# A change to a kernel

A Trainium2 kernel in Tile. Each change is traced through the code before it is run; then its result is given, and at the end why.

## The inputs

From the reference program:

~~~python
D_MODEL = 1024
BATCH = 1
SEQ = 1024
DEPTH = 1
N_MIXERS = 2
D_FF = 4 * D_MODEL
EPS = 1e-6
GLA_HEADS = 4
GLA_DK = D_MODEL // 2
GLA_DV = D_MODEL
GLA_HEAD_K = GLA_DK // GLA_HEADS
GLA_HEAD_V = GLA_DV // GLA_HEADS
GLA_GATE_RANK = 16
GLA_GATE_NORM = 16.0
GLA_CHUNK = 64
GLA_IN = 2 * GLA_DK + 2 * GLA_DV + GLA_GATE_RANK
FOX_HEADS = 16
FOX_HEAD_DIM = D_MODEL // FOX_HEADS
FOX_BLOCK = 128
FOX_IN = 3 * D_MODEL + FOX_HEADS + D_MODEL
kernel_name = "gla_fox_interleaved_hybrid"
_drawn_inputs = setup_inputs
def setup_inputs(seed: int = 0) -> dict:
    key = jax.random.key(seed)
    ks = jax.random.split(key, 24)
    f32 = jnp.float32
    nrm = lambda k, shape, fan_in: jax.random.normal(k, shape, f32) * (fan_in ** -0.5)
    gain = lambda k, n: 1.0 + 0.05 * jax.random.normal(k, (n,), f32)
    return {
        "x": jax.random.normal(ks[0], (BATCH, SEQ, D_MODEL), f32),
        "l0_norm_mix": gain(ks[1], D_MODEL),
        "l0_w_in": nrm(ks[2], (D_MODEL, GLA_IN), D_MODEL),
        "l0_w_gk_up": nrm(ks[3], (GLA_GATE_RANK, GLA_DK), GLA_GATE_RANK),
        "l0_b_gk": 0.1 * jax.random.normal(ks[4], (GLA_DK,), f32),
        "l0_g_onorm": gain(ks[5], GLA_HEAD_V),
        "l0_w_out": nrm(ks[6], (GLA_DV, D_MODEL), GLA_DV),
        "l0_norm_ffn": gain(ks[7], D_MODEL),
        "l0_w_ff1": nrm(ks[8], (D_MODEL, D_FF), D_MODEL),
        "l0_w_ff2": nrm(ks[9], (D_FF, D_MODEL), D_FF),
        "l1_norm_mix": gain(ks[10], D_MODEL),
        "l1_w_in": nrm(ks[11], (D_MODEL, FOX_IN), D_MODEL),
        "l1_b_f": jax.random.uniform(ks[12], (FOX_HEADS,), f32, 1.0, 5.0),
        "l1_g_q": gain(ks[13], FOX_HEAD_DIM),
        "l1_g_k": gain(ks[14], FOX_HEAD_DIM),
        "l1_w_out": nrm(ks[15], (D_MODEL, D_MODEL), D_MODEL),
        "l1_norm_ffn": gain(ks[16], D_MODEL),
        "l1_w_ff1": nrm(ks[17], (D_MODEL, D_FF), D_MODEL),
        "l1_w_ff2": nrm(ks[18], (D_FF, D_MODEL), D_FF),
        "final_norm": gain(ks[19], D_MODEL),
    }
def setup_inputs(seed=0):
    import zlib
    import numpy as np
    out = dict(_drawn_inputs(seed))
    spreads = {}
    factors = {}
    for name, (base, spread) in spreads.items():
        noise = np.random.default_rng([zlib.crc32(name.encode()), seed]).standard_normal(out[name].shape)
        drawn = base * np.exp(spread * noise) if base else spread * noise
        out[name] = __import__('jax').numpy.asarray(drawn.astype(out[name].dtype))
    for name, factor in factors.items():
        out[name] = (out[name] * factor).astype(out[name].dtype)
    return out
~~~

## The kernel

This version passes the check below.

~~~python
from contextlib import ExitStack
import concourse.bass as bass
import concourse.tile as tile
from concourse import mybir
from concourse._compat import with_exitstack
from concourse.masks import make_identity
F32 = mybir.dt.float32
F32R = mybir.dt.float32r
BF16 = mybir.dt.bfloat16
U16 = mybir.dt.uint16
I32 = mybir.dt.int32
AF = mybir.ActivationFunctionType
ALU = mybir.AluOpType
P = 128
T = 1024
D = 1024
KT = D // P
TT = T // P
H = 4
DV = 256
FF = 4096
NF = FF // P
EPS = 1e-6
GN = 1.0 / 16.0
QS = 128.0 ** -0.5
MID = 63
LEVELS = (64, 32, 16, 8, 4, 2, 1)
RANGE = 960.0
def order_after(tc, inst, other):
    tc.add_manual_dep(
        inst.ins, other.ins.name,
        mybir.DependencyInfo(mybir.DependencyClass.Sync, mybir.DependencyReason.DATA),
        reason="memory of the earlier phase",
    )
def pairs(a, b, span=None):
    n, m = span or len(a), len(b)
    i = j = 0
    while i < len(a) or j < m:
        if j * n <= i * m and j < m or i == len(a):
            b[j]()
            j += 1
        else:
            a[i]()
            i += 1
@with_exitstack
def hybrid_trunk(ctx: ExitStack, tc: tile.TileContext, x, xT, w_head, w_r, w_gk, w_up,
                 w_out, w_ff1, w_ff2, vecs, g_fin, out):
    nc = tc.nc
    act, dve, pe, pool = nc.scalar, nc.vector, nc.tensor, nc.gpsimd
    sb = ctx.enter_context(tc.tile_pool(name="sb", bufs=1))
    ps = ctx.enter_context(tc.tile_pool(name="ps", bufs=1, space=bass.MemoryType.PSUM))
    act.preload_act_table_set("natural_log_exp_and_others")
    BUFS = dict(big=4, raw=2, w8=3, v8=2, qk=5, og=8, L=2, t4=3, at=1, t2=2, c4=2,
                S=1, Shl=1, on=2, wup=1, st=8, mm=5, gl=3)
    SHAPE = dict(big=[P, 8, 512], raw=[P, 1024], w8=[P, 2, 1024], v8=[P, 2, 1024], qk=[P, 1024],
                 og=[P, 1024], L=[P, 2, 512], t4=[P, 2, 512], at=[P, 512], t2=[P, 512],
                 c4=[P, 1024], S=[P, DV], Shl=[P, 2, DV], on=[P, DV], wup=[P, 512], st=[P, 8],
                 mm=[P, 512], gl=[P, 512])
    count = [0]
    def new(tag, dtype=F32):
        count[0] += 1
        pool_ = ps if tag in ("mm", "gl") else sb
        return pool_.tile(SHAPE[tag], dtype, tag=tag, bufs=BUFS[tag], name=f"{tag}{count[0]}")
    def f32(ap):
        return ap.bitcast(F32)
    def flat(ap):
        return ap.rearrange("p a b -> p (a b)")
    def mm(o, w, m, start, stop):
        pe.matmul(o, w, m, start=start, stop=stop)
    def mm3(o, whi, wlo, mhi, mlo, start, stop):
        mm(o, whi, mhi, start, False)
        mm(o, whi, mlo, False, False)
        mm(o, wlo, mhi, False, stop)
    def split(hi, lo, src):
        act.activation(hi, src, AF.Copy)
        dve.tensor_tensor(lo, src, f32(hi), op=ALU.subtract)
    vec = sb.tile([P, 30], F32, name="vec")
    nc.scalar.dma_start(vec[:, 0:22], vecs)
    g_mix, b_gk, g_on, g_ffn = vec[:, 0:8], vec[:, 8:12], vec[:, 12:14], vec[:, 14:22]
    one, eps, nb_gk = vec[:, 22:23], vec[:, 23:24], vec[:, 24:28]
    pool.memset(one, 1.0)
    pool.memset(eps, EPS)
    pool.tensor_scalar(nb_gk, b_gk, -1.0, None, op0=ALU.mult)
    ident = sb.tile([P, P], F32, name="ident")
    make_identity(nc, ident)
    ones = sb.tile([P, P], F32, name="ones")
    pool.memset(ones, 1.0)
    cmask = sb.tile([P, 1, P], F32, name="cmask")
    pool.memset(cmask, 1.0)
    pool.affine_select(cmask[:, 0, :], cmask[:, 0, :], [[1, P]], ALU.is_ge, 0.0, base=0, channel_multiplier=-1)
    top = sb.tile([P, 8 * H], F32, name="top")
    def rstd_of(y, ss, n, cnt):
        st = new("st")
        a, t = st[:, 0:n], new("st")[:, 0:n]
        act.activation(y, ss, AF.Ln, scale=1.0 / cnt, bias=eps)
        act.activation(y, y, AF.Exp, scale=-0.5)
        dve.tensor_scalar(a, ss, 1.0 / cnt, EPS, op0=ALU.mult, op1=ALU.add)
        dve.tensor_tensor(t, y, y, op=ALU.mult)
        dve.scalar_tensor_tensor(t, t, -0.5, a, op0=ALU.mult, op1=ALU.mult)
        dve.scalar_tensor_tensor(y, t, 1.5, y, op0=ALU.add, op1=ALU.mult)
    def bc(ap, shape):
        return ap.to_broadcast(shape)
    def unit(src, tag="w8", cuts=1):
        raw = new("raw")
        hl = new(tag, F32R)
        with tc.high_priority():
            n = 1024 // cuts
            for c in range(cuts):
                cs = slice(c * n, (c + 1) * n)
                nc.sync.dma_start(raw[:, cs], src[:, cs])
                split(hl[:, 0, cs], hl[:, 1, cs], raw[:, cs])
        return hl
    def run(general):
        stat = {n: sb.tile([P, w], F32, tag=n, bufs=1, name=f"{n}{int(general)}")
                for n, w in dict(ss1=8, rstd1=8, ss2=8, rstd2=8, ss3=16, rstd3=8).items()}
        ss1, rstd1, ss2, rstd2, ss3, rstd3 = (stat[n] for n in ("ss1", "rstd1", "ss2", "rstd2", "ss3", "rstd3"))
        xs = [[new("big", F32R) for hl in range(2)] for hf in range(2)]
        def X(hf, hl, kt):
            return xs[hf][hl][:, kt, :]
        def xtok(t, hl, kt):
            return xs[t // 4][hl][:, kt, (t % 4) * P:(t % 4) * P + P]
        def load_x(kt):
            raw = new("og")
            g = g_mix[:, kt:kt + 1]
            for hf in range(2):
                r = raw[:, hf * 512:(hf + 1) * 512]
                if kt == 0:
                    nc.scalar.dma_start(r, xT[kt * P:(kt + 1) * P, hf * 512:(hf + 1) * 512])
                elif hf == 0:
                    nc.scalar.dma_start(raw, xT[kt * P:(kt + 1) * P, :])
                dve.tensor_scalar(X(hf, 0, kt), r, g, None, op0=ALU.mult)
                dve.scalar_tensor_tensor(X(hf, 1, kt), r, g, f32(X(hf, 0, kt)), op0=ALU.mult, op1=ALU.subtract)
        pq = [new("mm") for _ in range(2)]
        pk = [new("mm") for _ in range(2)]
        pv = [new("mm")] + [new("gl") for _ in range(3)]
        u = None
        for kt in range(KT):
            if kt % 2 == 0:
                u = unit(w_head[0, kt // 2], cuts=2 if kt == 0 else 1)
            load_x(kt)
            w = [u[:, hl, (kt % 2) * 512:(kt % 2) * 512 + 512] for hl in range(2)]
            st, sp = kt == 0, kt == KT - 1
            for hf in range(2):
                for o, c0 in ((pq, 0), (pk, P)):
                    mm3(o[hf], w[0][:, c0:c0 + P], w[1][:, c0:c0 + P], X(hf, 0, kt), X(hf, 1, kt), st, sp)
                for t in range(4 * hf, 4 * hf + 4):
                    o = pv[t // 2][:, (t % 2) * DV:(t % 2) * DV + DV]
                    mm3(o, xtok(t, 0, kt), xtok(t, 1, kt), w[0][:, 256:512], w[1][:, 256:512],
                        st and t % 2 == 0, sp and t % 2 == 1)
        for t in range(TT):
            xr = new("og")
            nc.sync.dma_start(xr, x[t * P:(t + 1) * P, :])
            act.activation(xr, xr, AF.Square, accum_out=ss1[:, t:t + 1])
        rstd_of(rstd1, ss1, 8, D)
        rbc = new("c4")
        for hf in range(2):
            dg = new("t2")
            pb = new("mm")
            for c in range(4):
                cs = slice(c * P, c * P + P)
                dve.tensor_scalar(dg[:, cs], ident, rstd1[:, hf * 4 + c:hf * 4 + c + 1], None, op0=ALU.mult)
                mm(pb[:, cs], ones, dg[:, cs], True, True)
            act.activation(rbc[:, hf * 512:(hf + 1) * 512], pb, AF.Copy)
        def half(hf):
            return slice(hf * 512, hf * 512 + 512)
        def evac_q(dst, hf, p_, scale):
            if scale is None:
                dve.tensor_tensor(dst[:, half(hf)], p_, rbc[:, half(hf)], op=ALU.mult)
            else:
                dve.scalar_tensor_tensor(dst[:, half(hf)], p_, scale, rbc[:, half(hf)], op0=ALU.mult, op1=ALU.mult)
        def evac_v(v8, t, p_):
            c = t % 4
            dst = [v8[:, hl, c * DV:(c + 1) * DV] for hl in range(2)]
            act.activation(dst[0], p_, AF.Copy, scale=rstd1[:, t:t + 1])
            dve.scalar_tensor_tensor(dst[1], p_, rstd1[:, t:t + 1], f32(dst[0]), op0=ALU.mult, op1=ALU.subtract)
        q, k, A, v, og = {}, {}, {}, {}, {}
        q[0], k[0] = new("qk"), new("qk")
        for hf in range(2):
            evac_q(q[0], hf, pq[hf], QS)
            evac_q(k[0], hf, pk[hf], None)
        for hf in range(2):
            v[0, hf] = new("v8", F32R)
            for t in range(4 * hf, 4 * hf + 4):
                evac_v(v[0, hf], t, pv[t // 2][:, (t % 2) * DV:(t % 2) * DV + DV])
        wgr = new("og")
        nc.sync.dma_start(wgr[:, 0:128], w_gk)
        wgs = new("og", F32R)
        wgr3 = wgr[:, 0:128].rearrange("p (k r) -> p k r", r=16)
        wgs5 = wgs.rearrange("p (k g b r) -> p k g b r", k=8, g=4, b=2)
        for g in range(4):
            split(wgs5[:, :, g, 0, :], wgs5[:, :, g, 1, :], wgr3)
        wur = new("og")
        for g in range(8):
            nc.sync.dma_start(wur[g * 16:(g + 1) * 16, 0:512], w_up)
        wus = new("wup", F32R)
        act.activation(wus, wur[:, 0:512], AF.Copy)
        for r0 in (32, 96):
            rs = slice(r0, r0 + 32)
            dve.tensor_tensor(wus[rs, :], wur[rs, 0:512], f32(wus[rs, :]), op=ALU.subtract)
        gk = new("c4", F32R)
        for hf in range(2):
            pg = new("mm")
            for kt in range(KT):
                for hl in range(2):
                    mm(pg, wgs[:, kt * P:(kt + 1) * P], X(hf, hl, kt), kt == 0 and hl == 0, kt == KT - 1 and hl == 1)
            tg = new("t2")
            dve.tensor_tensor(tg, pg, rbc[:, half(hf)], op=ALU.mult)
            act.activation(gk[:, half(hf)], tg, AF.Copy)
            dve.tensor_tensor(gk[64:128, half(hf)], tg[64:128, :], f32(gk[64:128, half(hf)]), op=ALU.subtract)
        ops = {}
        state = {}
        def gate(h, hf):
            if hf == 0:
                A[h] = new("qk")
            zp = new("gl")
            mm(zp, wus[:, h * P:(h + 1) * P], gk[:, half(hf)], True, True)
            l, r = new("t2"), new("t2")
            act.activation(l, zp, AF.Abs, bias=b_gk[:, h:h + 1])
            act.activation(l, l, AF.Exp, scale=-1.0)
            act.activation(l, l, AF.Ln, bias=one)
            act.activation(r, zp, AF.Relu, scale=-1.0, bias=nb_gk[:, h:h + 1])
            dve.tensor_tensor(r, r, l, op=ALU.add)
            ah = A[h][:, half(hf)]
            for c in range(4):
                cs = slice(c * P, c * P + P)
                dve.tensor_tensor_scan(ah[:, cs], ones, r[:, cs], 0.0, op0=ALU.mult, op1=ALU.add)
        def chunks(ap):
            return ap.rearrange("p (c t) -> p c t", t=P)
        def prep_fast(h, hf):
            a = chunks(A[h][:, half(hf)])
            L = new("L")
            lq, lk = L[:, 0, :], L[:, 1, :]
            dve.tensor_tensor(chunks(lq), a, bc(a[:, :, MID:MID + 1], [P, 4, P]), op=ALU.subtract)
            act.activation(lk, lq, AF.Exp, scale=GN)
            act.activation(lq, lq, AF.Exp, scale=-GN)
            e = state[h, hf] = new("st")
            e3 = e.rearrange("p (b c) -> p b c", b=2)
            act.activation(e3[:, 0, :].unsqueeze(2), a[:, :, MID:MID + 1], AF.Exp, scale=-GN)
            pool.tensor_copy(e3[:, 1, :].unsqueeze(2), chunks(lq)[:, :, P - 1:P])
            pool.tensor_copy(top[:, 8 * h + 4 * hf:8 * h + 4 * hf + 4].unsqueeze(2), a[:, :, P - 1:P])
            dve.tensor_tensor(lq, lq, q[h][:, half(hf)], op=ALU.mult)
            dve.tensor_tensor(lk, lk, k[h][:, half(hf)], op=ALU.mult)
            dp = new("gl")
            for c in range(4):
                cs = slice(c * P, c * P + P)
                mm(dp[:, cs], lk[:, cs], lq[:, cs], True, True)
            at = new("at")
            dve.tensor_tensor(chunks(at), chunks(dp), bc(cmask, [P, 4, P]), op=ALU.mult)
            finish_prep(h, hf, at, lq, lk)
        def finish_prep(h, hf, at, lq, lk):
            ah, qb, kd = (new("t4", F32R) for _ in range(3))
            split(ah[:, 0, :], ah[:, 1, :], at)
            split(qb[:, 0, :], qb[:, 1, :], lq)
            kp = new("gl")
            for c in range(4):
                cs = slice(c * P, c * P + P)
                pe.transpose(kp[:, cs], lk[:, cs], ident)
            split(kd[:, 0, :], kd[:, 1, :], kp)
            ops[h, hf] = ah, qb, kd
        def prep_general(h, hf):
            a = A[h][:, half(hf)]
            qh, kh = q[h][:, half(hf)], k[h][:, half(hf)]
            at = new("at")
            pool.memset(at, 0.0)
            dp = new("gl")
            for c in range(4):
                cs = slice(c * P, c * P + P)
                mm(dp[:, cs], kh[:, cs], qh[:, cs], True, True)
            dve.copy_predicated(chunks(at), bc(ident.bitcast(I32).unsqueeze(1), [P, 4, P]), chunks(dp))
            for s in LEVELS:
                nb = 64 // s
                L = new("L")
                lq, lk = L[:, 0, :], L[:, 1, :]
                a3 = a.rearrange("p (n t) -> p n t", t=2 * s)
                d3 = lq.rearrange("p (n t) -> p n t", t=2 * s)
                q3 = qh.rearrange("p (n t) -> p n t", t=2 * s)
                dve.tensor_tensor(d3, a3, bc(a3[:, :, s - 1:s], [P, 4 * nb, 2 * s]), op=ALU.subtract)
                act.activation(d3[:, :, s:], d3[:, :, s:], AF.Exp, scale=-GN)
                act.activation(d3[:, :, :s], d3[:, :, :s], AF.Exp, scale=GN)
                dve.tensor_tensor(lk, lq, kh, op=ALU.mult)
                dve.tensor_tensor(d3[:, :, s:], d3[:, :, s:], q3[:, :, s:], op=ALU.mult)
                lp = new("gl")
                for c in range(4):
                    mm(lp[:, c * 64:(c + 1) * 64], lk[:, c * P:(c + 1) * P], d3[:, c * nb:(c + 1) * nb, s:], True, True)
                a4 = at.rearrange("p (c n t) -> p c n t", c=4, t=2 * s)[:, :, :, s:]
                m4 = bc(level_mask[s].bitcast(U16).rearrange("p o (n t) -> p o n t", t=s), [P, 4, nb, s])
                dve.copy_predicated(a4, m4, lp[:, 0:256].rearrange("p (c n t) -> p c n t", c=4, t=s))
            L = new("L")
            lq, lk = L[:, 0, :], L[:, 1, :]
            act.activation(lq, a, AF.Exp, scale=-GN)
            e = state[h, hf] = new("st")
            e3 = e.rearrange("p (b c) -> p b c", b=2)
            pool.memset(e3[:, 0, :], 1.0)
            pool.tensor_copy(e3[:, 1, :].unsqueeze(2), chunks(lq)[:, :, P - 1:P])
            dve.tensor_tensor(lq, lq, qh, op=ALU.mult)
            dve.tensor_tensor(chunks(lk), chunks(a), bc(chunks(a)[:, :, P - 1:P], [P, 4, P]), op=ALU.subtract)
            act.activation(lk, lk, AF.Exp, scale=GN)
            dve.tensor_tensor(lk, lk, kh, op=ALU.mult)
            finish_prep(h, hf, at, lq, lk)
        def chunk(h, c):
            hf, cc = c // 4, c % 4
            (ah, qb, kd), v8 = ops[h, hf], v[h, hf]
            ks = slice(cc * P, cc * P + P)
            vs = slice(cc * DV, cc * DV + DV)
            o_, s_ = new("gl"), None
            o = o_[:, 0:DV]
            if c > 0:
                S = state[h, "S"]
                mm3(o, qb[:, 0, ks], qb[:, 1, ks], S[:, 0, :], S[:, 1, :], True, False)
            mm3(o, ah[:, 0, ks], ah[:, 1, ks], v8[:, 0, vs], v8[:, 1, vs], c == 0, True)
            if c < TT - 1:
                s_ = o_[:, DV:2 * DV]
                mm3(s_, kd[:, 0, ks], kd[:, 1, ks], v8[:, 0, vs], v8[:, 1, vs], True, True)
                e = state[h, hf].rearrange("p (b c) -> p b c", b=2)
                if general:
                    g_here, g_next = e[:, 1, cc:cc + 1], None
                else:
                    en = state[h, (c + 1) // 4].rearrange("p (b c) -> p b c", b=2)
                    g_here, g_next = state.get((h, "g")), new("st")[:, 0:1]
                    pool.tensor_tensor(g_next, e[:, 1, cc:cc + 1], en[:, 0, (c + 1) % 4:(c + 1) % 4 + 1], op=ALU.mult)
                    state[h, "g"] = g_next
                if c == 0:
                    state[h, "Z"] = new("S")
                    dve.tensor_copy(state[h, "Z"], s_)
                else:
                    dve.scalar_tensor_tensor(state[h, "Z"], state[h, "Z"], g_here, s_, op0=ALU.mult, op1=ALU.add)
                S = state[h, "S"] = new("Shl", F32R)
                Z = state[h, "Z"]
                if general:
                    split(S[:, 0, :], S[:, 1, :], Z)
                else:
                    act.activation(S[:, 0, :], Z, AF.Copy, scale=g_next)
                    dve.scalar_tensor_tensor(S[:, 1, :], Z, g_next, f32(S[:, 0, :]), op0=ALU.mult, op1=ALU.subtract)
            if c == 0:
                og[2 * h], og[2 * h + 1] = new("og"), new("og")
            ss = new("st")
            on = new("on")
            act.activation(on, o, AF.Square, accum_out=ss[:, 0:1])
            rstd_of(ss[:, 1:2], ss[:, 0:1], 1, DV)
            act.activation(on, o, AF.Copy, scale=ss[:, 1:2])
            tp = new("gl")
            for j in range(2):
                pe.transpose(tp[:, j * P:(j + 1) * P], on[:, j * P:(j + 1) * P], ident)
            for j in range(2):
                act.activation(og[2 * h + j][:, c * P:(c + 1) * P], tp[:, j * P:(j + 1) * P], AF.Copy,
                               scale=g_on[:, j:j + 1])
        prep = prep_general if general else prep_fast
        def gla_steps(h):
            res = [lambda hf=hf: gate(h, hf) for hf in range(2)]
            if not general:
                res += [lambda hf=hf: prep(h, hf) for hf in range(2)]
            for hf in range(2):
                if general:
                    res.append(lambda hf=hf: prep(h, hf))
                res += [lambda c=c: chunk(h, c) for c in range(4 * hf, 4 * hf + 4)]
            return res
        def proj(u, hf):
            p_ = new("mm")
            for kt in range(KT):
                ws = slice(kt * P, (kt + 1) * P)
                mm3(p_, u[:, 0, ws], u[:, 1, ws], X(hf, 0, kt), X(hf, 1, kt), kt == 0, kt == KT - 1)
            return p_
        def q_steps(h):
            box = {}
            def go(which, hf):
                if hf == 0:
                    box["u"] = unit(w_head[h, which])
                    (q, k)[which][h] = new("qk")
                evac_q((q, k)[which][h], hf, proj(box["u"], hf), (QS, None)[which])
            return [lambda w=w, hf=hf: go(w, hf) for w in range(2) for hf in range(2)]
        def v_steps(h):
            box = {}
            def go(t):
                if t == 0:
                    box["u"] = [unit(w_head[h, 2]), unit(w_head[h, 3])]
                if t % 4 == 0:
                    v[h, t // 4] = new("v8", F32R)
                p_ = new("mm")
                for kt in range(KT):
                    u = box["u"][kt // 4]
                    ws = slice((kt % 4) * DV, (kt % 4 + 1) * DV)
                    mm3(p_[:, 0:DV], xtok(t, 0, kt), xtok(t, 1, kt), u[:, 0, ws], u[:, 1, ws], kt == 0, kt == KT - 1)
                evac_v(v[h, t // 4], t, p_[:, 0:DV])
            return [lambda t=t: go(t) for t in range(TT)]
        def r_steps(h):
            box = {}
            def go(j, hf):
                if hf == 0:
                    box[j] = unit(w_r[2 * h + j])
                rr, e = new("t2"), new("t2")
                dve.tensor_tensor(rr, proj(box[j], hf), rbc[:, half(hf)], op=ALU.mult)
                act.activation(e, rr, AF.Exp, scale=-1.0)
                act.activation(e, e, AF.Ln, bias=one)
                act.activation(e, e, AF.Exp, scale=-1.0)
                dve.tensor_tensor(rr, rr, e, op=ALU.mult)
                o = og[2 * h + j][:, half(hf)]
                box["last"] = dve.tensor_tensor(o, o, rr, op=ALU.mult)
                return box["last"]
            return [lambda j=j, hf=hf: go(j, hf) for hf in range(2) for j in range(2)]
        pairs(gla_steps(0), q_steps(1) + v_steps(1))
        pairs(gla_steps(1), q_steps(2) + r_steps(0) + v_steps(2))
        pairs(gla_steps(2), q_steps(3) + r_steps(1) + v_steps(3))
        pairs(gla_steps(3), r_steps(2))
        last = [f() for f in r_steps(3)][1]
        ogs = [[new("big", F32R) for hl in range(2)] for hf in range(2)]
        for hf in range(2):
            for i in range(8):
                split(ogs[hf][0][:, i, :], ogs[hf][1][:, i, :], og[i][:, half(hf)])
        x1 = {}
        wtags = ["w8", "w8", "w8", "v8", "v8"]
        wn = [0]
        def unit2(src):
            wn[0] += 1
            return unit(src, wtags[(wn[0] - 1) % 5])
        def out_proj(hf, dh, units):
            for c in range(4):
                t = hf * 4 + c
                if t not in x1:
                    x1[t] = new("qk") if t < 5 else flat(new("L" if t < 7 else "t4"))
                    order_after(tc, nc.sync.dma_start(x1[t], x[t * P:(t + 1) * P, :]), last)
                p_ = new("mm")
                ks = slice(c * P, c * P + P)
                for kt in range(KT):
                    u = units[kt // 2]
                    ws = slice((kt % 2) * 512, (kt % 2) * 512 + 512)
                    mm3(p_, ogs[hf][0][:, kt, ks], ogs[hf][1][:, kt, ks], u[:, 0, ws], u[:, 1, ws],
                        kt == 0, kt == KT - 1)
                xd = x1[t][:, half(dh)]
                dve.tensor_tensor(xd, p_, xd, op=ALU.add)
        x1t = {}
        def X1(hf, hl, kt):
            if hf == 0:
                return x1t[0, hl, kt // 2][:, half(kt % 2)]
            return x1t[1, hl][:, kt, :]
        def norm2(hf):
            xn = []
            for c in range(4):
                t = hf * 4 + c
                xt = flat(new("t4")) if c < 2 else new("c4")
                act.activation(xt, x1[t], AF.Square, accum_out=ss2[:, t:t + 1])
                rstd_of(rstd2[:, t:t + 1], ss2[:, t:t + 1], 1, D)
                dve.tensor_scalar(xt, x1[t], rstd2[:, t:t + 1], None, op0=ALU.mult)
                xn.append(xt)
            for kt in range(KT):
                if hf == 0 and kt % 2 == 0:
                    x1t[0, 0, kt // 2], x1t[0, 1, kt // 2] = new("og", F32R), new("og", F32R)
                elif hf == 1 and kt == 0:
                    x1t[1, 0], x1t[1, 1] = new("big", F32R), new("big", F32R)
                p_ = new("gl")
                for c in range(4):
                    pe.transpose(p_[:, c * P:(c + 1) * P], xn[c][:, kt * P:(kt + 1) * P], ident)
                hi, lo = X1(hf, 0, kt), X1(hf, 1, kt)
                act.activation(hi, p_, AF.Copy, scale=g_ffn[:, kt:kt + 1])
                dve.scalar_tensor_tensor(lo, p_, g_ffn[:, kt:kt + 1], f32(hi), op0=ALU.mult, op1=ALU.subtract)
        wo0 = [unit2(w_out[i]) for i in range(4)]
        out_proj(0, 0, wo0)
        wo1 = [unit2(w_out[4 + i]) for i in range(4)]
        out_proj(0, 1, wo1)
        norm2(0)
        out_proj(1, 1, wo1)
        wo0 = [unit2(w_out[i]) for i in range(4)]
        out_proj(1, 0, wo0)
        norm2(1)
        gfin = None
        NB = NF // 2
        for b in range(NB):
            u1 = [unit2(w_ff1[2 * b + f]) for f in range(2)]
            a = new("big", F32R).rearrange("p (f l h) t -> p f l h t", f=2, l=2)
            for hf in range(2):
                for f in range(2):
                    p_ = new("mm")
                    for kt in range(KT):
                        ws = slice(kt * P, (kt + 1) * P)
                        mm3(p_, u1[f][:, 0, ws], u1[f][:, 1, ws], X1(hf, 0, kt), X1(hf, 1, kt), kt == 0, kt == KT - 1)
                    r = new("t2" if (2 * hf + f) % 3 != 2 else "at")
                    act.activation(r, p_, AF.Relu)
                    dve.tensor_tensor(r, r, r, op=ALU.mult)
                    split(a[:, f, 0, hf, :], a[:, f, 1, hf, :], r)
            u2 = [unit2(w_ff2[2 * b + f]) for f in range(2)]
            if b == NB - 1:
                gfin = new("c4")
                nc.sync.dma_start(gfin, g_fin)
            for t in range(TT):
                ks = slice((t % 4) * P, (t % 4) * P + P)
                y = flat(new("t4")) if b == NB - 1 else None
                for dh in range(2):
                    p_ = new("mm")
                    for f in range(2):
                        mm3(p_, a[:, f, 0, t // 4, ks], a[:, f, 1, t // 4, ks],
                            u2[f][:, 0, half(dh)], u2[f][:, 1, half(dh)], f == 0, f == 1)
                    xd = x1[t][:, half(dh)]
                    dve.tensor_tensor(xd, p_, xd, op=ALU.add)
                    if b == NB - 1:
                        act.activation(y[:, half(dh)], xd, AF.Square, accum_out=ss3[:, 2 * t + dh:2 * t + dh + 1])
                if b == NB - 1:
                    ss = ss3[:, 2 * t:2 * t + 1]
                    dve.tensor_tensor(ss, ss, ss3[:, 2 * t + 1:2 * t + 2], op=ALU.add)
                    rstd_of(rstd3[:, t:t + 1], ss, 1, D)
                    for dh in range(2):
                        dve.scalar_tensor_tensor(y[:, half(dh)], x1[t][:, half(dh)], rstd3[:, t:t + 1],
                                                 gfin[:, half(dh)], op0=ALU.mult, op1=ALU.mult)
                        nc.sync.dma_start(out[t * P:(t + 1) * P, half(dh)], y[:, half(dh)])
    run(False)
    over = new("st")
    dve.tensor_reduce(over[:, 0:1], top, axis=mybir.AxisListType.X, op=ALU.max)
    dve.tensor_scalar(over[:, 1:2], over[:, 0:1], RANGE, None, op0=ALU.is_gt)
    pf = new("gl")
    mm(pf[:, 0:1], ones, over[:, 1:2], True, True)
    flag = sb.tile([P, 1], I32, name="flag")
    dve.tensor_copy(flag, pf[:, 0:1])
    go_general = nc.values_load(flag[0:1, 0:1], min_val=0, max_val=P)
    with tc.If(go_general > 0):
        level_mask = {}
        masks = new("on").bitcast(BF16)
        pool.memset(masks, 1.0)
        for n, s in enumerate(LEVELS):
            nb = 64 // s
            m = masks[:, n * 64:(n + 1) * 64].unsqueeze(1)
            mv = m.rearrange("p o (b t) -> p (o b) t", t=s)
            pool.affine_select(mv, mv, [[-2 * s, nb], [0, s]], ALU.is_ge, 0.0, base=0, channel_multiplier=1)
            pool.affine_select(mv, mv, [[2 * s, nb], [0, s]], ALU.is_ge, 0.0, base=s - 1, channel_multiplier=-1)
            level_mask[s] = m
        run(True)
def lay_out(inputs):
    import numpy as np
    def f(name):
        return np.asarray(inputs[name])
    x = f("x").reshape(T, D)
    w_in = f("l0_w_in")
    wq, wk, wv, wr, wg = (w_in[:, a:b] for a, b in ((0, 512), (512, 1024), (1024, 2048), (2048, 3072), (3072, 3088)))
    def stat(w):
        return w.reshape(KT, P, -1).transpose(1, 0, 2)
    w_head = np.empty((H, 4, P, 1024), np.float32)
    h0 = np.concatenate([wq[:, :P], wk[:, :P], wv[:, :DV]], axis=1)
    w_head[0] = h0.reshape(4, 2, P, 512).transpose(0, 2, 1, 3).reshape(4, P, 1024)
    for h in range(1, H):
        w_head[h, 0] = stat(wq[:, h * P:(h + 1) * P]).reshape(P, 1024)
        w_head[h, 1] = stat(wk[:, h * P:(h + 1) * P]).reshape(P, 1024)
        w_head[h, 2:] = wv[:, h * DV:(h + 1) * DV].reshape(2, 4, P, DV).transpose(0, 2, 1, 3).reshape(2, P, 1024)
    w_r = wr.reshape(KT, P, 8, P).transpose(2, 1, 0, 3).reshape(8, P, 1024)
    w_out = f("l0_w_out").reshape(4, 2, P, 2, 512).transpose(3, 0, 2, 1, 4).reshape(8, P, 1024)
    w_ff1 = f("l0_w_ff1").reshape(KT, P, NF, P).transpose(2, 1, 0, 3).reshape(NF, P, 1024)
    w_ff2 = f("l0_w_ff2").reshape(NF, P, 1024)
    vecs = np.concatenate([f("l0_norm_mix").reshape(8, P).T, f("l0_b_gk").reshape(4, P).T,
                           f("l0_g_onorm").reshape(2, P).T, f("l0_norm_ffn").reshape(8, P).T], axis=1)
    arrays = dict(
        x=x, xT=x.T, w_head=w_head, w_r=w_r, w_gk=stat(wg).reshape(P, 128), w_up=f("l0_w_gk_up"),
        w_out=w_out, w_ff1=w_ff1, w_ff2=w_ff2, vecs=vecs,
        g_fin=np.broadcast_to(f("final_norm").reshape(1, D), (P, D)),
    )
    return {n: np.ascontiguousarray(a) for n, a in arrays.items()}
def kernel(**inputs):
    import concourse.bacc as bacc
    from concourse.bass_utils import run_bass_kernel_spmd
    arrays = lay_out(inputs)
    nc = bacc.Bacc("TRN2", target_bir_lowering=False, num_devices=1)
    args = {n: nc.dram_tensor(f"in_{n}", a.shape, mybir.dt.from_np(a.dtype), kind="ExternalInput").ap()
            for n, a in arrays.items()}
    args["out"] = nc.dram_tensor("out_y", (T, D), F32, kind="ExternalOutput").ap()
    with tile.TileContext(nc) as tc:
        hybrid_trunk(tc, **args)
    r = run_bass_kernel_spmd(nc, [{f"in_{n}": a for n, a in arrays.items()}], core_ids=[0])
    return r.results[0]["out_y"].reshape(1, T, D)
~~~

## The check

Each version is built for the chip and then run in the instruction-level simulator with its race detector on. The run must end, and the outputs must be finite and agree with the reference within bounds. A version can fail by a data race, a semaphore race, a deadlock, NaN or inf, wrong values, a read of memory that it has not written, or a refusal by the build. The simulator fills memory that was never written with NaN and refuses most reads of bytes that still belong to an earlier tile. Tile gives a tile its slot at its first write; tiles of one tag take their slots in the order in which the code first writes them, while other ready work may be reordered; a deadlock over slots is found when the kernel is built.

## Change 1, to the kernel above

~~~diff
--- before.py
+++ after.py
@@ -50,10 +50,10 @@
     sb = ctx.enter_context(tc.tile_pool(name="sb", bufs=1))
     ps = ctx.enter_context(tc.tile_pool(name="ps", bufs=1, space=bass.MemoryType.PSUM))
     act.preload_act_table_set("natural_log_exp_and_others")
-    BUFS = dict(big=4, raw=2, w8=3, v8=2, qk=5, og=8, L=2, t4=3, at=1, t2=2, c4=2,
-                S=1, Shl=1, on=2, wup=1, st=8, mm=5, gl=3)
+    BUFS = dict(big=4, raw=2, w8=3, v8=2, qk=5, og=8, L=2, t4=3, at=1, t2=1, c4=2,
+                S=1, Shl=1, on=2, wup=1, st=8, mm=4, gl=4)
     SHAPE = dict(big=[P, 8, 512], raw=[P, 1024], w8=[P, 2, 1024], v8=[P, 2, 1024], qk=[P, 1024],
-                 og=[P, 1024], L=[P, 2, 512], t4=[P, 2, 512], at=[P, 512], t2=[P, 512],
+                 og=[P, 1024], L=[P, 2, 512], t4=[P, 2, 512], at=[P, 512], t2=[P, 2, 512],
                  c4=[P, 1024], S=[P, DV], Shl=[P, 2, DV], on=[P, DV], wup=[P, 512], st=[P, 8],
                  mm=[P, 512], gl=[P, 512])
     count = [0]
@@ -90,13 +90,15 @@
     pool.affine_select(cmask[:, 0, :], cmask[:, 0, :], [[1, P]], ALU.is_ge, 0.0, base=0, channel_multiplier=-1)
     top = sb.tile([P, 8 * H], F32, name="top")
     def rstd_of(y, ss, n, cnt):
-        st = new("st")
-        a, t = st[:, 0:n], new("st")[:, 0:n]
+        m, t = new("st")[:, 0:n], new("st")[:, 0:n]
         act.activation(y, ss, AF.Ln, scale=1.0 / cnt, bias=eps)
         act.activation(y, y, AF.Exp, scale=-0.5)
-        dve.tensor_scalar(a, ss, 1.0 / cnt, EPS, op0=ALU.mult, op1=ALU.add)
-        dve.tensor_tensor(t, y, y, op=ALU.mult)
-        dve.scalar_tensor_tensor(t, t, -0.5, a, op0=ALU.mult, op1=ALU.mult)
+        dve.tensor_scalar(m, ss, -0.5 / cnt, -0.5 * EPS, op0=ALU.mult, op1=ALU.add)
+        if n == 1:
+            dve.scalar_tensor_tensor(t, y, y, m, op0=ALU.mult, op1=ALU.mult)
+        else:
+            dve.tensor_tensor(t, y, y, op=ALU.mult)
+            dve.tensor_tensor(t, t, m, op=ALU.mult)
         dve.scalar_tensor_tensor(y, t, 1.5, y, op0=ALU.add, op1=ALU.mult)
     def bc(ap, shape):
         return ap.to_broadcast(shape)
@@ -125,19 +127,19 @@
             for hf in range(2):
                 r = raw[:, hf * 512:(hf + 1) * 512]
                 if kt == 0:
-                    nc.scalar.dma_start(r, xT[kt * P:(kt + 1) * P, hf * 512:(hf + 1) * 512])
+                    nc.sync.dma_start(r, xT[kt * P:(kt + 1) * P, hf * 512:(hf + 1) * 512])
                 elif hf == 0:
-                    nc.scalar.dma_start(raw, xT[kt * P:(kt + 1) * P, :])
+                    nc.sync.dma_start(raw, xT[kt * P:(kt + 1) * P, :])
                 dve.tensor_scalar(X(hf, 0, kt), r, g, None, op0=ALU.mult)
                 dve.scalar_tensor_tensor(X(hf, 1, kt), r, g, f32(X(hf, 0, kt)), op0=ALU.mult, op1=ALU.subtract)
         pq = [new("mm") for _ in range(2)]
         pk = [new("mm") for _ in range(2)]
-        pv = [new("mm")] + [new("gl") for _ in range(3)]
+        pv = [new("gl") for _ in range(4)]
         u = None
         for kt in range(KT):
+            load_x(kt)
             if kt % 2 == 0:
                 u = unit(w_head[0, kt // 2], cuts=2 if kt == 0 else 1)
-            load_x(kt)
             w = [u[:, hl, (kt % 2) * 512:(kt % 2) * 512 + 512] for hl in range(2)]
             st, sp = kt == 0, kt == KT - 1
             for hf in range(2):
@@ -154,8 +156,8 @@
         rstd_of(rstd1, ss1, 8, D)
         rbc = new("c4")
         for hf in range(2):
-            dg = new("t2")
-            pb = new("mm")
+            dg = new("t2")[:, 0, :]
+            pb = new("gl")
             for c in range(4):
                 cs = slice(c * P, c * P + P)
                 dve.tensor_scalar(dg[:, cs], ident, rstd1[:, hf * 4 + c:hf * 4 + c + 1], None, op0=ALU.mult)
@@ -203,7 +205,7 @@
             for kt in range(KT):
                 for hl in range(2):
                     mm(pg, wgs[:, kt * P:(kt + 1) * P], X(hf, hl, kt), kt == 0 and hl == 0, kt == KT - 1 and hl == 1)
-            tg = new("t2")
+            tg = new("t2")[:, 0, :]
             dve.tensor_tensor(tg, pg, rbc[:, half(hf)], op=ALU.mult)
             act.activation(gk[:, half(hf)], tg, AF.Copy)
             dve.tensor_tensor(gk[64:128, half(hf)], tg[64:128, :], f32(gk[64:128, half(hf)]), op=ALU.subtract)
@@ -214,7 +216,8 @@
                 A[h] = new("qk")
             zp = new("gl")
             mm(zp, wus[:, h * P:(h + 1) * P], gk[:, half(hf)], True, True)
-            l, r = new("t2"), new("t2")
+            lr = new("t2")
+            l, r = lr[:, 0, :], lr[:, 1, :]
             act.activation(l, zp, AF.Abs, bias=b_gk[:, h:h + 1])
             act.activation(l, l, AF.Exp, scale=-1.0)
             act.activation(l, l, AF.Ln, bias=one)
@@ -240,6 +243,9 @@
             pool.tensor_copy(top[:, 8 * h + 4 * hf:8 * h + 4 * hf + 4].unsqueeze(2), a[:, :, P - 1:P])
             dve.tensor_tensor(lq, lq, q[h][:, half(hf)], op=ALU.mult)
             dve.tensor_tensor(lk, lk, k[h][:, half(hf)], op=ALU.mult)
+            ops[h, hf] = lq, lk
+        def scores_fast(h, hf):
+            lq, lk = ops[h, hf]
             dp = new("gl")
             for c in range(4):
                 cs = slice(c * P, c * P + P)
@@ -334,40 +340,55 @@
             if c == 0:
                 og[2 * h], og[2 * h + 1] = new("og"), new("og")
             ss = new("st")
-            on = new("on")
+            on = ops["on", c % 2] = new("on")
             act.activation(on, o, AF.Square, accum_out=ss[:, 0:1])
             rstd_of(ss[:, 1:2], ss[:, 0:1], 1, DV)
             act.activation(on, o, AF.Copy, scale=ss[:, 1:2])
+        def chunk_out(h, c):
+            on = ops["on", c % 2]
             tp = new("gl")
             for j in range(2):
                 pe.transpose(tp[:, j * P:(j + 1) * P], on[:, j * P:(j + 1) * P], ident)
             for j in range(2):
                 act.activation(og[2 * h + j][:, c * P:(c + 1) * P], tp[:, j * P:(j + 1) * P], AF.Copy,
                                scale=g_on[:, j:j + 1])
-        prep = prep_general if general else prep_fast
         def gla_steps(h):
-            res = [lambda hf=hf: gate(h, hf) for hf in range(2)]
-            if not general:
-                res += [lambda hf=hf: prep(h, hf) for hf in range(2)]
-            for hf in range(2):
-                if general:
-                    res.append(lambda hf=hf: prep(h, hf))
-                res += [lambda c=c: chunk(h, c) for c in range(4 * hf, 4 * hf + 4)]
-            return res
-        def proj(u, hf):
-            p_ = new("mm")
-            for kt in range(KT):
+            if general:
+                return [[lambda: gate(h, 0)], [lambda: gate(h, 1)]] + [
+                    f for hf in range(2) for f in
+                    [[lambda hf=hf: prep_general(h, hf)]] +
+                    [[lambda c=c: chunk(h, c), lambda c=c: chunk_out(h, c)] for c in range(4 * hf, 4 * hf + 4)]]
+            return [[lambda: gate(h, 0), lambda: gate(h, 1)],
+                    [lambda: prep_fast(h, 0)],
+                    [lambda: scores_fast(h, 0), lambda: prep_fast(h, 1)],
+                    [lambda: chunk(h, 0)],
+                    [lambda: chunk(h, 1), lambda: chunk_out(h, 0)],
+                    [lambda: chunk(h, 2), lambda: chunk_out(h, 1)],
+                    [lambda: chunk(h, 3), lambda: chunk_out(h, 2)],
+                    [lambda: scores_fast(h, 1), lambda: chunk_out(h, 3)],
+                    [lambda: chunk(h, 4)],
+                    [lambda: chunk(h, 5), lambda: chunk_out(h, 4)],
+                    [lambda: chunk(h, 6), lambda: chunk_out(h, 5)],
+                    [lambda: chunk(h, 7), lambda: chunk_out(h, 6)],
+                    [lambda: chunk_out(h, 7)]]
+        def proj(box, u, hf, part):
+            if part == 0:
+                box["p"] = new("mm")
+            for kt in range(4 * part, 4 * part + 4):
                 ws = slice(kt * P, (kt + 1) * P)
-                mm3(p_, u[:, 0, ws], u[:, 1, ws], X(hf, 0, kt), X(hf, 1, kt), kt == 0, kt == KT - 1)
-            return p_
+                mm3(box["p"], u[:, 0, ws], u[:, 1, ws], X(hf, 0, kt), X(hf, 1, kt), kt == 0, kt == KT - 1)
+            return box["p"]
         def q_steps(h):
             box = {}
-            def go(which, hf):
-                if hf == 0:
+            def go(which, hf, part):
+                if hf == 0 and part == 0:
                     box["u"] = unit(w_head[h, which])
                     (q, k)[which][h] = new("qk")
-                evac_q((q, k)[which][h], hf, proj(box["u"], hf), (QS, None)[which])
-            return [lambda w=w, hf=hf: go(w, hf) for w in range(2) for hf in range(2)]
+                p_ = proj(box, box["u"], hf, part)
+                if part == 1:
+                    evac_q((q, k)[which][h], hf, p_, (QS, None)[which])
+            return [lambda w=w, hf=hf, part=part: go(w, hf, part)
+                    for w in range(2) for hf in range(2) for part in range(2)]
         def v_steps(h):
             box = {}
             def go(t):
@@ -384,24 +405,39 @@
             return [lambda t=t: go(t) for t in range(TT)]
         def r_steps(h):
             box = {}
-            def go(j, hf):
-                if hf == 0:
+            def go(j, hf, part):
+                if hf == 0 and part == 0:
                     box[j] = unit(w_r[2 * h + j])
-                rr, e = new("t2"), new("t2")
-                dve.tensor_tensor(rr, proj(box[j], hf), rbc[:, half(hf)], op=ALU.mult)
-                act.activation(e, rr, AF.Exp, scale=-1.0)
-                act.activation(e, e, AF.Ln, bias=one)
-                act.activation(e, e, AF.Exp, scale=-1.0)
-                dve.tensor_tensor(rr, rr, e, op=ALU.mult)
-                o = og[2 * h + j][:, half(hf)]
-                box["last"] = dve.tensor_tensor(o, o, rr, op=ALU.mult)
-                return box["last"]
-            return [lambda j=j, hf=hf: go(j, hf) for hf in range(2) for j in range(2)]
-        pairs(gla_steps(0), q_steps(1) + v_steps(1))
-        pairs(gla_steps(1), q_steps(2) + r_steps(0) + v_steps(2))
-        pairs(gla_steps(2), q_steps(3) + r_steps(1) + v_steps(3))
-        pairs(gla_steps(3), r_steps(2))
-        last = [f() for f in r_steps(3)][1]
+                p_ = proj(box, box[j], hf, part)
+                if part == 1:
+                    re = new("t2")
+                    rr, e = re[:, 0, :], re[:, 1, :]
+                    dve.tensor_tensor(rr, p_, rbc[:, half(hf)], op=ALU.mult)
+                    act.activation(e, rr, AF.Exp, scale=-1.0)
+                    act.activation(e, e, AF.Ln, bias=one)
+                    act.activation(e, e, AF.Exp, scale=-1.0)
+                    dve.tensor_tensor(rr, rr, e, op=ALU.mult)
+                    o = og[2 * h + j][:, half(hf)]
+                    return dve.tensor_tensor(o, o, rr, op=ALU.mult)
+            return [lambda j=j, hf=hf, part=part: go(j, hf, part)
+                    for hf in range(2) for j in range(2) for part in range(2)]
+        def all_of(fs):
+            return lambda: [f() for f in fs]
+        vs = {h: v_steps(h) for h in range(1, H)}
+        fill = {0: q_steps(1) + vs[1][:4],
+                1: vs[1][4:] + q_steps(2) + r_steps(0) + vs[2][:4],
+                2: vs[2][4:] + q_steps(3) + r_steps(1) + vs[3][:4],
+                3: vs[3][4:] + r_steps(2)}
+        for h in range(H):
+            pairs([all_of(fs) for fs in gla_steps(h)], fill[h])
+        last = [f() for f in r_steps(3)][3]
+        if not general:
+            over = new("st")
+            dve.tensor_reduce(over[:, 0:1], top, axis=mybir.AxisListType.X, op=ALU.max)
+            dve.tensor_scalar(over[:, 1:2], over[:, 0:1], RANGE, None, op0=ALU.is_gt)
+            pf = new("gl")
+            mm(pf[:, 0:1], ones, over[:, 1:2], True, True)
+            dve.tensor_copy(flag, pf[:, 0:1])
         ogs = [[new("big", F32R) for hl in range(2)] for hf in range(2)]
         for hf in range(2):
             for i in range(8):
@@ -467,12 +503,13 @@
             u1 = [unit2(w_ff1[2 * b + f]) for f in range(2)]
             a = new("big", F32R).rearrange("p (f l h) t -> p f l h t", f=2, l=2)
             for hf in range(2):
+                rs = new("t2" if hf == 0 else "t4")
                 for f in range(2):
                     p_ = new("mm")
                     for kt in range(KT):
                         ws = slice(kt * P, (kt + 1) * P)
                         mm3(p_, u1[f][:, 0, ws], u1[f][:, 1, ws], X1(hf, 0, kt), X1(hf, 1, kt), kt == 0, kt == KT - 1)
-                    r = new("t2" if (2 * hf + f) % 3 != 2 else "at")
+                    r = rs[:, f, :]
                     act.activation(r, p_, AF.Relu)
                     dve.tensor_tensor(r, r, r, op=ALU.mult)
                     split(a[:, f, 0, hf, :], a[:, f, 1, hf, :], r)
@@ -482,7 +519,7 @@
                 nc.sync.dma_start(gfin, g_fin)
             for t in range(TT):
                 ks = slice((t % 4) * P, (t % 4) * P + P)
-                y = flat(new("t4")) if b == NB - 1 else None
+                y = new("og") if b == NB - 1 else None
                 for dh in range(2):
                     p_ = new("mm")
                     for f in range(2):
@@ -500,14 +537,8 @@
                         dve.scalar_tensor_tensor(y[:, half(dh)], x1[t][:, half(dh)], rstd3[:, t:t + 1],
                                                  gfin[:, half(dh)], op0=ALU.mult, op1=ALU.mult)
                         nc.sync.dma_start(out[t * P:(t + 1) * P, half(dh)], y[:, half(dh)])
+    flag = sb.tile([P, 1], I32, name="flag")
     run(False)
-    over = new("st")
-    dve.tensor_reduce(over[:, 0:1], top, axis=mybir.AxisListType.X, op=ALU.max)
-    dve.tensor_scalar(over[:, 1:2], over[:, 0:1], RANGE, None, op0=ALU.is_gt)
-    pf = new("gl")
-    mm(pf[:, 0:1], ones, over[:, 1:2], True, True)
-    flag = sb.tile([P, 1], I32, name="flag")
-    dve.tensor_copy(flag, pf[:, 0:1])
     go_general = nc.values_load(flag[0:1, 0:1], min_val=0, max_val=P)
     with tc.If(go_general > 0):
         level_mask = {}
~~~

### Trace

1. The hunks in order.
 - BUFS/SHAPE: t2 goes from 2×[P,512] to 1×[P,2,512]; mm 5→4, gl 3→4.
 - `rstd_of`: new algebra, with a fused form for n==1.
 - `load_x`: DMAs move to sync and the call precedes `unit`.
 - `pv` takes four gl banks, `pb` moves to gl, and `dg`, `tg`, `l`/`r` become slices of a t2 tile.
 - `prep_fast` is cut and `scores_fast` added; `chunk` is cut and `chunk_out` added through `ops["on", c % 2]`.
 - `gla_steps` returns lists of functions; `proj`, q and r steps gain `part`; v steps are split over two heads through `fill`.
 - `last` takes index [3]; the flag computation moves inside `run`.
 - The FFN's `r` lives in t2/t4 tiles and `y` in og.

2. Space. t2 held 2×2048 = 4096 B per partition and now holds 1×4096 B. PSUM is 4+4 = 8 banks of 2 KiB, as 5+3 was. No other tag changes size, and flag is the same tile. Space is unchanged.

3. `rstd_of`. m = ss·(-0.5/cnt) - 0.5·EPS = -0.5·a. For n==1, `scalar_tensor_tensor(t, y, y, m, mult, mult)` gives (y·y)·m, and `y` as scalar is a legal [P,1] fp32 operand (rstd2, rstd3 and `ss[:,1:2]` are single columns). For n=8 two tensor_tensors give the same value. Then y = (t+1.5)·y, the same Newton step. It still takes two st tiles, so the count is unchanged.

4. Opening PSUM. pq and pk fill all 4 mm slots and pv fills all 4 gl slots. Can `pb = new("gl")` ever get a bank, given that `evac_q` needs rbc, which needs pb? pv[0] is freed by `evac_v` for t=0,1, which reads only `rstd1` and pv and writes `v[0, 0]` in a free v8 slot. That work is later in code but ready, and its tag order is independent of gl. The old version had the same shape: mm's 5 slots were pq, pk and pv[0], and pb needed pv[0] freed the same way. After pb, rbc is written, then pq and pk are freed for `pg`. No cycle. The second `dg` waits for the first dg's matmuls, which need only pb(0).

5. Start flags in pv. `st and t % 2 == 0` clears the bank once; the odd t then finds clear bits and overwrites. Each pv tile is still one whole bank, and the issue order of t is unchanged.

6. `load_x` before `unit`. Eight raws fit og's 8 slots. The fourth unit's split waits for the first w8 slot, freed by the kt=0,1 matmuls, whose x loads are written earlier. The DMA for kt=0 still covers both halves. Tile's tracking covers the queue change.

7. Lifetimes in the fast path. `ops[h, hf] = lq, lk` is read by `scores_fast` before `finish_prep` overwrites that key. L has 2 slots: half 0 and half 1 of one head. Half 0 is dead after scores_fast(h,0), half 1 after scores_fast(h,1), and the next head's prep_fast comes after both. t4 has 3 slots, taken by ah, qb, kd of half 0; scores_fast(h,1) comes after chunk(h,3) in the list, so its three tiles wait only on earlier code. At c=3, `en = state[h, 1]` was set in prep_fast(h,1), in the third list entry.

8. `on`. Does any chunk replace a key before its reader? Order: chunk0 (key 0), chunk1 (key 1), out0, chunk2 (key 0), out1, chunk3 (key 1), out2, scores, out3, chunk4 (key 0), chunk5 (key 1), out4, and at the end chunk7, out6, out7. Each out precedes the next tile on its key. Two tiles live, two slots. In gl, the order is o_(c), tp(c-1); o_(c) needs on(c-2) freed, and tp(c-2) is written before o_(c). Closed.

9. v across heads. `vs[1][4:]` is called inside head 1, so chunk(1,4) must come later. In `pairs` n=13, m=24: b0 before a0; after a0, 13≤24 gives b1; after a1, 26 and 39≤48 give b2 and b3. So t=4..7 are done before a2, and chunk 4 is a8. For head 3, m=12: b1, b2, b3 need i=2, 3, 4, still before a8. The general list has 12 entries with chunk 4 again at index 8; m=12 puts b3 at i=3.
 The slot for v[1,0]: b8 of fill[0] needs 104≤12i, i=9, after chunk(0,3) = a6, which frees v[0,0]. v[1,1] reuses v[0,1]'s slot, free after chunk(0,7). For heads 1 and 2 the new half is b20: 260≤24i, i=11, also late enough.

10. Weights. The v units hold two w8 slots over the head boundary, but fill[0] ends with v3 and fill[1] begins with v4, so no other unit falls between. r steps hold two; the v units after them get the third slot and one freed by r, all earlier in code.

11. `part`. `box["p"]` is made at part 0 and the next step in the list is part 1 of the same (j,hf) or (w,hf). kt runs 0..3 then 4..7, start at 0 and stop at 7. GLA steps between use only gl banks, so the open mm group is undisturbed. qk: q1,k1,A1,q2,k2 = 5 slots at most, head 0's being dead.

12. r and og. r_steps(h) runs in fill[h+1], after chunk_out(h,7); r_steps(3) after the loop. `last` at index 3 is hf=0, j=1, part=1, which returns the instruction, the same one as before; index 2 would have been None.

13. Flag. `flag` is assigned before `run(False)`, so the closure finds it. `top`'s 32 columns are written by eight prep_fast calls before the reduce. values_load comes after the write.

14. FFN. rs is a t2 tile for hf=0 and a t4 tile for hf=1. t4: x1[7] holds one, norm2's two xn tiles are freed by its transposes. `y` in og: eight x1t tiles hold all 8 slots until the last block's hf=0 FF1, which precedes every `y` write in code. `[P,1024]` fits `half(dh)`. Both halves of y are written before the DMAs.

15. Names. `prep` is gone and has no caller; run's `vs` is shadowed locally in `chunk`, and its `rs` is read by no closure. The lambdas bind hf, c and part by default values.

16. No fault is found. The riskiest access is pb taking a gl bank while pv fills all four; it closes on `evac_v` needing only `rstd1`. Next is v[h,1] being written inside its own head, closed by the pairs count in step 9. The forecast is that the version passes, with leftover risk in the builder's slot scheduling.

Verdict before the run: it passes the check (chance of passing: 87 in 100).

### Result

The version passed the check.

## Why change 1 passed

A near version deadlocked:

~~~text
DeadlockException: Deadlock detected!
Tile t242_501 (needed by I-503, InstTensorScalarPtr from kernel.py::163) is waiting for a slot of tag 't2' of pool 'sb' (bufs=1); all of that tag's slots are held by t240_490.
Tile mm41_491 (needed by I-493, InstMatmult from kernel.py::69) is waiting for a slot of tag 'mm' of pool 'ps' (bufs=4); all of that tag's slots are held by mm5_89, mm6_90, mm7_91, mm8_92.
Tile w8133_967 (needed by I-969, InstActivation from kernel.py::75) is waiting for a slot of tag 'w8' of pool 'sb' (bufs=3); all of that tag's slots are held by w8131_962, w858_604, w896_787.
[cut]
~~~

From that version to this one:

~~~diff
--- before.py
+++ after.py
@@ -158,5 +158,5 @@
         for hf in range(2):
             dg = new("t2")[:, 0, :]
-            pb = new("mm")
+            pb = new("gl")
             for c in range(4):
                 cs = slice(c * P, c * P + P)
~~~

The change leaves four mm slots, and `pq` and `pk` fill them all. They are released only by `evac_q`, which reads `rbc`, and `rbc` is copied out of `pb`. The line that keeps this open is `pb = new("gl")`. The four gl banks hold `pv`, and `evac_v` empties those with `rstd1` alone, so a gl bank comes free without `rbc`.

The near version has `pb = new("mm")`, the only line that differs. Its message shows the loop. Tile mm41, needed by the matmul I-493, waits while mm5, mm6, mm7 and mm8 hold the tag. By the order of the `new` calls these four are the two `pq` and two `pk` tiles, and mm41 is the first `pb`. Tile t242, the second `dg`, waits for the single t2 slot held by t240, the first `dg`, whose matmuls cannot write mm41. The w8 line is likely a later consequence.

In the kernel before the change, `pb` also came from mm, but mm had five slots and the fifth held `pv[0]`, which `evac_v` frees. The deciding rule, slots given at first write and a cycle found at the build, comes from the stated check and the message.

On a chip. No chip run of this version is shown, and a pass in the simulator leaves that open.

The trace in hindsight. The forecast was right. Step 4 decided it: it asked whether `pb` can get a bank and closed the question with `evac_v` reading only `rstd1`. The near version's message confirms the dependency from the other side.
Step 8 is false where it says "o_(c) needs on(c-2) freed". `o_` needs only a gl slot for its first write; the tile that needs on(c-2) freed is the new `on` of chunk c. The conclusion stands, because `chunk_out` of c-2 is written before chunk c.
The pass settles the leftover doubt of step 16 about slot scheduling in the build.

To carry over. When a change cuts a tag's slots or moves tiles between PSUM tags, list the tiles that fill the tag at each new request, and check that at least one can be released without the result of the tile being requested.
